# A change to a kernel

A Trainium2 kernel in Tile for eight cores. Each change is traced through the code before it is run; then its result is given, and at the end why.

## The inputs

From the reference program:

~~~python
D_MODEL = 1024
BATCH = 1
SEQ = 1024
DEPTH = 2
EPS = 1e-6
ROPE_THETA = 10000.0
MASK_VALUE = -1e30
DN_HEADS = 4
DN_DK = 128
DN_DV = 128
DN_CONV = 4
DN_CHUNK = 64
SC_CHANNELS = 512
SC_CONV = 3
HG_HEADS = 4
HG_DK = 128
HG_DV = 128
HG_CHUNK = 64
SWA_PATTERNS = ((128, 1), (512, 4), (2048, 16))
SWA_HEADS = 4
SWA_DH = 128
FFN_HIDDEN = -(-8 * D_MODEL // (3 * 256)) * 256
DN_W = DN_HEADS * DN_DK
DN_VW = DN_HEADS * DN_DV
AB_SPLITS = (2 * DN_W + DN_VW, DN_VW, DN_HEADS, DN_HEADS, SC_CHANNELS, SC_CHANNELS, SC_CHANNELS)
AB_IN = sum(AB_SPLITS)
AB_OUT = DN_VW + SC_CHANNELS
HG_W = HG_HEADS * HG_DK
HG_VW = HG_HEADS * HG_DV
SWA_W = len(SWA_PATTERNS) * SWA_HEADS * SWA_DH
CD_SPLITS = (HG_W, HG_W, HG_VW, HG_VW, SWA_W, SWA_W, SWA_W)
CD_IN = sum(CD_SPLITS)
CD_OUT = HG_VW + SWA_HEADS * SWA_DH
N_EVEN = (DEPTH + 1) // 2
N_ODD = DEPTH // 2
kernel_name = 'hybrid_deltanet_shortconv_hgrn2_dilated_swa'
_drawn_inputs = setup_float32
def setup_float32(seed: int = 0) -> dict:
    key = jax.random.key(0)
    keys = iter(jax.random.split(key, 24))
    f32 = jnp.float32
    def dense(shape, fan_in):
        return jax.random.normal(next(keys), shape, f32) * (fan_in ** -0.5)
    def gain(shape):
        return 1.0 + 0.02 * jax.random.normal(next(keys), shape, f32)
    x = jax.random.normal(next(keys), (BATCH, SEQ, D_MODEL), f32)
    norm_mix_g = gain((DEPTH, D_MODEL))
    norm_ffn_g = gain((DEPTH, D_MODEL))
    norm_final_g = gain((D_MODEL,))
    ab_w_in = dense((N_EVEN, D_MODEL, AB_IN), D_MODEL)
    dn_conv_w = dense((N_EVEN, DN_CONV, 2 * DN_W + DN_VW), DN_CONV)
    dn_a_log = jnp.log(jax.random.uniform(next(keys), (N_EVEN, DN_HEADS), f32, 1.0, 16.0))
    dt = jnp.exp(jax.random.uniform(next(keys), (N_EVEN, DN_HEADS), f32, math.log(1e-3), math.log(1e-1)))
    dn_dt_bias = dt + jnp.log(-jnp.expm1(-dt))
    dn_norm_g = gain((N_EVEN, DN_DV))
    sc_conv_w = dense((N_EVEN, SC_CONV, SC_CHANNELS), SC_CONV)
    ab_w_out = dense((N_EVEN, AB_OUT, D_MODEL), AB_OUT)
    cd_w_in = dense((N_ODD, D_MODEL, CD_IN), D_MODEL)
    hg_lower_bounds = 0.1 * jax.random.normal(next(keys), (N_ODD, HG_W), f32)
    hg_norm_g = gain((N_ODD, HG_DV))
    cd_w_out = dense((N_ODD, CD_OUT, D_MODEL), CD_OUT)
    ffn_w_gate = dense((DEPTH, D_MODEL, FFN_HIDDEN), D_MODEL)
    ffn_w_up = dense((DEPTH, D_MODEL, FFN_HIDDEN), D_MODEL)
    ffn_w_down = dense((DEPTH, FFN_HIDDEN, D_MODEL), FFN_HIDDEN)
    return {'x': x, 'norm_mix_g': norm_mix_g, 'norm_ffn_g': norm_ffn_g, 'norm_final_g': norm_final_g,
            'ab_w_in': ab_w_in, 'dn_conv_w': dn_conv_w, 'dn_a_log': dn_a_log, 'dn_dt_bias': dn_dt_bias,
            'dn_norm_g': dn_norm_g, 'sc_conv_w': sc_conv_w, 'ab_w_out': ab_w_out,
            'cd_w_in': cd_w_in, 'hg_lower_bounds': hg_lower_bounds, 'hg_norm_g': hg_norm_g,
            'cd_w_out': cd_w_out, 'ffn_w_gate': ffn_w_gate, 'ffn_w_up': ffn_w_up, 'ffn_w_down': ffn_w_down}
def setup_float32(seed=0):
    import zlib
    import numpy as np
    out = dict(_drawn_inputs(seed))
    spreads = {}
    factors = {'norm_ffn_g': 3.262, 'norm_final_g': 2.998, 'dn_norm_g': 7.178, 'hg_norm_g': 8.0}
    for name, (base, spread) in spreads.items():
        noise = np.random.default_rng([zlib.crc32(name.encode()), seed]).standard_normal(out[name].shape)
        drawn = base * np.exp(spread * noise) if base else spread * noise
        out[name] = jnp.asarray(drawn.astype(out[name].dtype))
    for name, factor in factors.items():
        out[name] = (out[name] * factor).astype(out[name].dtype)
    return out
def setup_inputs():
    return {k: jnp.asarray(v).astype(jnp.bfloat16) for k, v in setup_float32(0).items()}
~~~

## The kernel

This version passes the check below. Parts that the changes do not touch are left out, as marked.

~~~python
import math
import numpy as np
import ml_dtypes
from concourse import mybir
import concourse.bass as bass
from concourse.kernels.custom_comms.mesh import tile_mesh_allgather_device, tile_mesh_alltoall_device
F32, BF = mybir.dt.float32, mybir.dt.bfloat16
ACT = mybir.ActivationFunctionType
ALU = mybir.AluOpType
AX = mybir.AxisListType
G = [list(range(8))]
NEG = -1e30
bf16 = ml_dtypes.bfloat16
DBG = None
NRING = 11
# ... lines 16 to 18 left out
def _consts():
    i = np.arange(128)
    s, t = i[:, None], i[None, :]
    ident = (s == t).astype(np.float32)
    upper = (s <= t).astype(np.float32)
    maskneg = np.where(s <= t, 0.0, NEG).astype(np.float32)
    swap = (s == (t + 64) % 128).astype(np.float32)
# ... lines 26 to 37 left out
    for par in (0, 1):
# ... lines 39 to 49 left out
    sin = np.where(i[:, None] < 64, -np.sin(ang), np.sin(ang))
# ... lines 51 to 53 left out
    msk = c(np.stack([np.concatenate([m, m1, m2], axis=1) for m in m0]))
    rope = c(np.concatenate([cos, sin], axis=1))
# ... lines 56 to 58 left out
def kernel(tc, ins, outs):
    nc = tc.nc
    out = outs[0]
    PE, V, S, P = nc.tensor, nc.vector, nc.scalar, nc.gpsimd
    pid = nc.partition_id()
    head = pid // 2
    half = pid % 2
    ca = pid // 4
    cst_d, cstf_d, msk_d, rope_d, ropep_d, flag_d = [
        nc.inline_tensor(a, name="ct%d" % i) for i, a in enumerate(_consts())
    ]
    def dump(t):
        n = 1
        for d in t.shape[1:]:
            n *= d
        eng = nc.gpsimd if t.dtype != BF else nc.sync
        names = "abcd"[: len(t.shape) - 1]
        if len(names) > 1:
            t = t.rearrange("p %s -> p (%s)" % (" ".join(names), " ".join(names)))
        nn = min(n, 8192)
        eng.dma_start(out=out[0].rearrange("(p x) d -> p (x d)", p=128)[:, 0:nn], in_=t[:, 0:nn])
    from contextlib import ExitStack
    with ExitStack() as es:
        cp = es.enter_context(tc.sbuf_pool(name="const", bufs=1))
        ring = es.enter_context(tc.sbuf_pool(name="ring", bufs=NRING))
        hp = es.enter_context(tc.sbuf_pool(name="hp", bufs=1))
        sp = es.enter_context(tc.sbuf_pool(name="sp", bufs=2))
        pp = es.enter_context(tc.psum_pool(name="pp", bufs=8))
        def ps(shape, dt=F32):
            return pp.tile(shape, dt, name="ps", tag="ps")
        def mm(o, l, r, start=True, stop=True, **kw):
            return PE.matmul(o, lhsT=l, rhs=r, start=start, stop=stop, **kw)
        seg = {"set": None, "acts": []}
        NOSYNC = mybir.DependencyInfo(mybir.DependencyClass.NoSync, mybir.DependencyReason.DATA)
        def actset(name):
            i = S.preload_act_table_set(name).ins
# ... lines 95 to 97 left out
        def A(*a, **kw):
            r = S.activation(*a, **kw).ins
            if seg["set"] is not None:
                tc.add_manual_dep(r, seg["set"].name, NOSYNC, reason="table segment")
            seg["acts"].append(r)
        actset(LNEXP)
        def gload(src, eng):
            g = sp.tile([128, 1024], BF, name="gbc", tag="gbc")
# ... lines 106 to 111 stand in the diff
        def load_w(slots, wsrc, i, c0):
            nc.sync.dma_start(out=slots[i // 4][:, :, i % 4, :], in_=wsrc[:, :, bass.ds(head * 128 + c0, 128)])
        def win_slots(n):
            return [ring.tile([128, 8, 4, 128], BF, name="rw%d" % i, tag="r") for i in range((n + 3) // 4)]
        def load_win(name, col0s):
            wsrc = ins[name][0].rearrange("(k p) c -> p k c", p=128)
            slots = win_slots(len(col0s))
# ... lines 119 to 129 stand in the diff
        load_x(0)
        nc.sync.dma_start(out=xhal[:], in_=ins["x"][0][508:512, :])
        g_bc = gload(ins["norm_mix_g"][0:1, :], nc.sync)
        load_x(1)
        cst = cp.tile([128, 128 * 10 + 192], BF, name="cst")
        nc.sync.dma_start(out=cst[:], in_=cst_d[:, :])
        ident = cst[:, 0:128]
        swap = cst[:, 128:256]
        ones = cst[:, 256:384]
        lev = [cst[:, 384 + 128 * i : 512 + 128 * i] for i in range(7)]
        hmask = cst[:, 1280:1472]
# ... lines 141 to 144 left out
        KB, QB, VB, ZB, SIB, GCB, GBB = range(7)
# ... lines 146 to 169 left out
        wout = load_wout("ab_w_out")
        g_ffn = gload(ins["norm_ffn_g"][0:1, :], nc.sync)
        eps = cp.tile([128, 6], F32, name="eps")
        cvals = [1.0, 0.0, 1e-6, math.log(128.0 ** -0.5), 4e-6, math.log(0.5)]
        for i, v in enumerate(cvals):
            V.memset(eps[:, i : i + 1], v)
        onec, zeroc, epsc, lnqc, eps4c, lnhc = [eps[:, i : i + 1] for i in range(6)]
        cols = cp.tile([128, 17], F32, name="cols")
        pt = ps([128, 17], BF)
        PE.transpose(pt[:], rows[:], ident[0:17, 0:17])
        V.tensor_copy(cols[:], pt[:])
        diag = cp.tile([128, 15, 128], BF, name="diag")
        for i in range(15):
            P.tensor_scalar(diag[:, i, :], ident, cols[:, i : i + 1], None, ALU.mult)
        nega = cp.tile([128, 2], F32, name="nega")
# ... lines 185 to 191 stand in the diff
            res = []
# ... lines 193 to 198 stand in the diff
                dt_ = ring.tile([128, 4, 1024], BF, name="rd", tag="r")
                nc.sync.dma_start(out=dt_[:, 0 : w // 128, :], in_=ds_[:, i * 4 : i * 4 + w // 128, :])
                res.append((gt, ut, dt_, w))
            return res
        def sumsq(h, junk, n=128):
            st = sp.tile([128, 4], F32, name="st", tag="st", bufs=4)
            A(junk, h, ACT.Square, bias=zeroc[0:n], accum_out=st[0:n, 0:1])
            return st
        def rstd_of(h, junk, n=128):
            st = sumsq(h, junk, n)
            A(st[0:n, 1:2], st[0:n, 0:1], ACT.Ln, bias=epsc[0:n], scale=1.0 / 1024)
            A(st[0:n, 2:3], st[0:n, 1:2], ACT.Exp, bias=zeroc[0:n], scale=-0.5)
            return st[0:n, 2:3]
        def rms(h, g, dst, n=128):
            r = rstd_of(h, dst, n)
            V.scalar_tensor_tensor(dst, h, r, g[0:n], ALU.mult, ALU.mult)
        def transpose_to(hn, dst_of, n=128):
            p_ = ps([128, 8, n], BF)
            for k in range(8):
                PE.transpose(p_[:, k, :], hn[0:n, k * 128 : k * 128 + 128], ident[0:n, 0:n])
            V.tensor_copy(dst_of(0, 4), p_[:, 0:4, :])
            S.copy(dst_of(4, 8), p_[:, 4:8, :])
        def norm_T(h, g):
            hn = sp.tile([128, 1024], BF, name="hn", tag="hn")
# ... lines 223 to 226 left out
        def scaled_T(h, g):
            hn = sp.tile([128, 1024], BF, name="hn", tag="hn")
            hT = sp.tile([128, 8, 128], BF, name="hT", tag="hT", bufs=1)
            junk = sp.tile([128, 1024], BF, name="hj", tag="hn")
# ... lines 231 to 235 left out
            for n in range(2):
                cs = slice(n * 512, n * 512 + 512)
                V.tensor_tensor(hn[:, cs], h[:, cs], g[:, cs], ALU.mult)
                p_ = ps([128, 4, 128], BF)
# ... lines 240 to 246 left out
        def allgather(srcs, pool):
            dst = [pool.tile([128, 8, x.shape[1]], BF, name="ev%d" % j) for j, x in enumerate(srcs)]
            with tc.collective(replica_groups=G, shared_outs=[d[:] for d in dst], sems=len(srcs)) as cc:
                incs = [cc.remote_dma_broadcast_einops(d[:], x, remote_sem=sm_, repeat="R p f -> S p R f")
                        for d, x, sm_ in zip(dst, srcs, cc.sems)]
                for d, inc, sm_ in zip(dst, incs, cc.sems):
                    cc.wait_inc(sm_, inc, acquire=[d[:]])
            return dst
        def out_proj(lhs, h):
            hn_ = hp.tile([128, 1024], F32, name="h", tag="h", bufs=2)
            for n in range(2):
                p_ = ps([128, 512])
# ... lines 259 to 262 left out
        def sigmoid(dst, x, neg=-1.0):
            e = sp.tile([128, 512], F32, name="sge", tag="sge", bufs=2)
            n = dst.shape[-1]
            A(e[:, 0:n], x, ACT.Exp, bias=zeroc, scale=neg)
            A(e[:, 0:n], e[:, 0:n], ACT.Ln, bias=onec)
            A(dst, e[:, 0:n], ACT.Exp, bias=zeroc, scale=-1.0)
        def rsqrt(dst, src, e, scale=1.0, lnmul=None):
# ... lines 270 to 272 left out
        def ffn(h, hTr, ws):
            hT, rh, rr = hTr
            with tc.sbuf_pool(name="ffn", bufs=2) as fp:
                d0, d1 = ps([128, 512]), ps([128, 512])
                def up(i):
                    gt, ut, dt_, w = ws[i]
                    pg, pu = ps([128, 512]), ps([128, 512])
# ... lines 280 to 290 left out
                def down(i, hd):
                    gt, ut, dt_, w = ws[i]
                    nb = w // 128
# ... lines 294 to 299 left out
                def down2(i, ht):
                    dt_, w = ws[i][2:]
                    nb = w // 128
# ... lines 303 to 306 left out
                with tc.manual_schedule(engines={mybir.EngineType.PE}):
                    hds = [up(0)]
                    for i in range(1, 6):
                        hds.append(up(i))
# ... lines 311 to 313 left out
                V.tensor_tensor(hn_[:, 0:512], d0[:], h[:, 0:512], ALU.add)
                V.tensor_tensor(hn_[:, 512:1024], d1[:], h[:, 512:1024], ALU.add)
            return hn_
        def state_exchange(sbf, pool):
            ev = pool.tile([128, 8, 128], BF, name="sev", tag="sev", bufs=1)
            tile_mesh_allgather_device(tc, ev[:], sbf, "R p f -> S p R f", replica_groups=G)
            sin = pool.tile([128, 128], BF, name="sin", tag="sin", bufs=1)
            V.tensor_scalar(sin[:], ev[:, bass.ds(head * 2, 1), :].rearrange("p a f -> p (a f)"), flag[:, 0:1], None, ALU.mult)
            return sin
# ... lines 323 to 328 stand in the diff
            rsqrt(rs[:], pss[:], e, 1.0 / 128)
            og = pool.tile([128, 512], F32, name="og", tag="og", bufs=1)
            V.tensor_tensor(og[:], psO[:], gate[:], ALU.mult)
            r = "p (b t) -> p b t"
            V.tensor_tensor(dst, og[:].rearrange(r, b=4), rs[:].rearrange(r, b=4), ALU.mult)
        ring0 = load_ffn(0)
        with tc.sbuf_pool(name="ab", bufs=1) as ap:
# ... lines 336 to 349 stand in the diff
            V.tensor_copy(wsel[:, :, 0:1], w8[:, :, bass.ds(head, 1)])
            V.tensor_copy(wsel[:, :, 1:2], w8[:, :, bass.ds(head + 4, 1)])
            pab = ps([128, 4, 2])
            for c in range(4):
                for k in range(8):
                    mm(pab[:, c, :], hTh[:, k, c * 128 : c * 128 + 128], wsel[:, k, :],
# ... lines 356 to 358 left out
            V.tensor_scalar(axx, pab[:, :, 1], nega[:, 1:2], None, ALU.add)
            A(aab, axx, ACT.Abs, bias=zeroc)
            A(e1, aab, ACT.Exp, bias=zeroc, scale=-1.0)
            A(l1, e1, ACT.Ln, bias=onec)
            A(bx, pab[:, :, 0], ACT.Exp, bias=zeroc, scale=-1.0)
            V.tensor_scalar(bx, bx, 1.0, None, ALU.add)
            V.reciprocal(beta, bx)
            V.scalar_tensor_tensor(gg, axx, 0.0, l1, ALU.max, ALU.add)
            V.tensor_scalar(gg, gg, nega[:, 0:1], None, ALU.mult)
            gU = ap.tile([128, 4, 128], F32, name="gU")
            P.tensor_tensor(gU[:], upper.unsqueeze(1).to_broadcast([128, 4, 128]), gg.unsqueeze(2).to_broadcast([128, 4, 128]), ALU.mult)
            bI = ap.tile([128, 4, 128], BF, name="bI")
            P.tensor_tensor(bI[:], ident.unsqueeze(1).to_broadcast([128, 4, 128]), beta.unsqueeze(2).to_broadcast([128, 4, 128]), ALU.mult)
            hal = ap.tile([128, 5, 4], BF, name="hal")
            def proj_steps(i, box):
                if i in (KB, QB, VB, SIB, GCB):
                    hi = (KB, QB, VB, SIB, GCB).index(i)
                    phal = ps([128, 4])
                    for k in range(8):
                        mm(phal[:], wab(i, k), hThal[:, k, :], start=k == 0, stop=k == 7)
                    V.tensor_scalar(hal[:, hi, :], phal[:], flag[:, 0:1], None, ALU.mult)
                box.append(ps([128, 512]))
                for k in range(8):
                    mm(box[0][:], wab(i, k), own(k), start=k == 0, stop=k == 7)
                    yield
# ... lines 384 to 393 left out
            def conv(i, p_):
# ... lines 395 to 401 left out
                dst = ap.tile([128, 512], BF, name="s%d" % i)
# ... lines 403 to 414 left out
            pq = proj(QB)
            conv(KB, pk)
            pv = proj(VB)
# ... lines 418 to 425 left out
            conv(VB, pv)
# ... lines 427 to 430 left out
            A(egc, gc[:], ACT.Exp, bias=zeroc)
            V.scalar_tensor_tensor(kbc, beta, -1.0, egc, ALU.mult, ALU.mult)
            V.tensor_tensor(kdc, pgr[:, :, 127], gc[:], ALU.subtract)
            A(kdc, kdc, ACT.Exp, bias=zeroc)
            A(gtot, pgr[:, :, 127], ACT.Exp, bias=zeroc)
            egr = ap.tile([128, 4, 128], BF, name="egr")
            A(egr[:], pgr[:], ACT.Exp, bias=zeroc)
            gm = ap.tile([128, 4, 128], F32, name="gm")
            V.tensor_tensor(gm[:], pgr[:], maskneg.unsqueeze(1).to_broadcast([128, 4, 128]), ALU.add)
            DT = ap.tile([128, 4, 128], BF, name="DT")
            for c in range(4):
                A(DT[:, c, :], gm[:, c, :], ACT.Exp, bias=ngc[:, c : c + 1])
            bDT = ap.tile([128, 4, 128], BF, name="bDT")
            V.tensor_tensor(bDT[:], pbr[:].rearrange("p (a b) -> p a b", a=4), DT[:], ALU.mult)
            def filler():
                b1 = []
                yield from proj_steps(SIB, b1)
                si = ap.tile([128, 512], BF, name="si")
                S.copy(si[:], b1[0][:])
                b2 = []
                yield from proj_steps(GCB, b2)
# ... lines 452 to 467 left out
            zg = ap.tile([128, 512], BF, name="zg")
            mix = ap.tile([128, 8, 256], BF, name="mix")
# ... lines 470 to 477 left out
            ptk = ps([128, 4, 2, 128], BF)
# ... lines 479 to 518 left out
            for i in range(1, 7):
# ... lines 520 to 531 left out
                for g in range(2):
                    X, XT, nW = Xs[g], XTs[g], nWs[g]
# ... lines 534 to 549 left out
            X = Xf
# ... lines 551 to 555 left out
            ZT = ap.tile([128, 4, 128], BF, name="ZT")
# ... lines 557 to 580 left out
            psO = ps([128, 512])
            pz_ = ps([128, 4, 128])
            for c in range(4):
# ... lines 584 to 591 left out
                V.scalar_tensor_tensor(SPb2[:], SPf[:], gtot[:, c : c + 1], pS[:], ALU.mult, ALU.add)
                if c < 3:
                    V.scalar_tensor_tensor(SPf2[:], SPf[:], gtot[:, c : c + 1], pS[:], ALU.mult, ALU.add)
                fill(2)
                SPf, SPb = SPf2, SPb2
            S.copy(ZT[:], pz_[:])
            sin = state_exchange(SPb[:, 0, :], ap)
            mm(psO[:], sin[:], ZT[:].rearrange("p a b -> p (a b)"), start=False, stop=True)
            fill(100)
            if DBG == "oT":
# ... lines 602 to 608 stand in the diff
            tile_mesh_alltoall_device(tc, mixr[:], mix[:], "R p S f -> S p R f", replica_groups=G)
        def lhs_ab(kt):
            ty, hh = kt // 4, kt % 4
            return mixr[:, bass.ds(ca + 2 * hh, 1), ty * 128 : ty * 128 + 128].rearrange("p a t -> p (a t)")
        h1 = out_proj(lhs_ab, h0)
        hTr = scaled_T(h1, g_ffn)
# ... lines 615 to 789 stand in the diff
                for c in range(4):
# ... lines 791 to 808 stand in the diff
                nb1 = min(b + 1, 3)
                nb2 = b + 1
                specs = [
                    (0, nb0, ks[0][:, t0 * 128 : (2 * b + 2) * 128], msk[:, 384 - nb0 * 128 : 384], [v0[:, t0 + j, :] for j in range(nb0)]),
                    (1, nb1, ks[1][:, (b + 1 - nb1) * 128 : (b + 1) * 128], msk[:, 768 - nb1 * 128 : 768], [v12[:, 0, b + 1 - nb1 + j, :] for j in range(nb1)]),
# ... lines 814 to 838 stand in the diff
                    tp = ps([128, 5, 128], BF)
                    for j in range(g0, g1):
                        PE.transpose(tp[:, j - g0, :], Pm[:, j, :], ident)
                    if g0 == 0:
# ... lines 843 to 853 stand in the diff
        swr = hp.tile([128, 4, 128], BF, name="swr")
        for q in range(2):
            V.tensor_copy(swr[:].rearrange("p h (j q) -> p h j q", q=2)[:, :, :, q], mr.rearrange("p (h q) f -> p h q f", q=2)[:, :, q, 128:192])
        def lhs_cd(kt):
            ty, hh = kt // 4, kt % 4
            if ty == 0:
                return mr[:, bass.ds(ca + 2 * hh, 1), 0:128].rearrange("p a t -> p (a t)")
# ... lines 861 to 863 left out
        g_bc = gload(ins["norm_final_g"][:].unsqueeze(0), P)
        h4 = ffn(h3, hTr, ring1)
# ... lines 866 to 871 left out
~~~

## The check

Each version is built for the chip and then run in the instruction-level simulator with its race detector on. The run must end, and the outputs must be finite and agree with the reference within bounds. A version can fail by a data race, a semaphore race, a deadlock, NaN or inf, wrong values, a read of memory that it has not written, or a refusal by the build. The simulator fills memory that was never written with NaN and refuses most reads of bytes that still belong to an earlier tile. Tile gives a tile its slot at its first write; tiles of one tag take their slots in the order in which the code first writes them, while other ready work may be reordered; a deadlock over slots is found when the kernel is built. The race detector takes semaphore waits and drains, with what follows from them, as order. Queue order serves between TensorE's matmuls and transposes, except in the row-tile case below; on another engine it does not order a compute instruction's write after an earlier compute instruction's read, whatever the distance. It also counts as data races, when nothing orders them, two engines on one PSUM bank and 32-partition quadrant, reads included; two matmuls from different row tiles of one tiling mode into one bank and quadrant; and two Pool instructions in which different Q7 cores both read or both write the same 16 partitions, the cores being counted from each operand's start partition. A wait on an engine's compute instruction covers its earlier compute instructions. Most reads of SBUF or PSUM bytes last written under another tensor's name are refused, padding included.

## Change 1, to the kernel above

~~~diff
--- before.py
+++ after.py
@@ -106,6 +106,13 @@
             eng.dma_start(out=g[:], in_=src.partition_broadcast(128).rearrange("a b c -> a (b c)"))
             return g
         xin = ring.tile([128, 4, 1024], BF, name="xin", tag="r")
+        xg = ring.tile([128, 4, 1024], BF, name="xg", tag="r")
+        wz = cp.tile([128, 512], BF, name="wz")
+        V.memset(wz[:], 0.0)
+        def warm(n):
+            t = ps([128, 512])
+            for _ in range(n):
+                mm(t[:], wz[:, 0:128], wz[:])
         xhal = sp.tile([4, 1024], BF, name="xhal", tag="hn")
         def load_x(b):
             nc.sync.dma_start(out=xin[:, b, :], in_=ins["x"][0][bass.ds(half * 512 + b * 128, 128), :])
@@ -119,11 +126,13 @@
             for i, c0 in enumerate(col0s):
                 load_w(slots, wsrc, i, c0)
             return lambda i, k: slots[i // 4][:, k, i % 4, :]
-        def load_wout(name):
+        def load_wout(name, gate=None):
             src = ins[name][0].rearrange("(k p) n -> p k n", p=128)
             slots = []
             for i in range(2):
                 t = ring.tile([128, 4, 1024], BF, name="ro%d" % i, tag="r")
+                if gate is not None and i == 0:
+                    gate(t)
                 nc.sync.dma_start(out=t[:], in_=src[:, 4 * i : 4 * i + 4, :])
                 slots.append(t)
             return lambda kt, n: slots[kt // 4][:, kt % 4, n * 512 : n * 512 + 512]
@@ -185,7 +194,7 @@
         A(nega[:, 0:1], ald[:, 0:1], ACT.Exp, bias=zeroc)
         V.tensor_scalar(nega[:, 0:1], nega[:, 0:1], -1.0, None, ALU.mult)
         V.tensor_copy(nega[:, 1:2], ald[:, 1:2])
-        def load_ffn(l):
+        def load_ffn(l, gate=None):
             gs = ins["ffn_w_gate"][l].rearrange("(k p) c -> p k c", p=128)
             us = ins["ffn_w_up"][l].rearrange("(k p) c -> p k c", p=128)
             ds_ = ins["ffn_w_down"][l].rearrange("(k p) c -> p k c", p=128)
@@ -193,6 +202,8 @@
             for i in range(6):
                 w = 512 if i < 5 else 256
                 gt = ring.tile([128, 8, 512], BF, name="rg", tag="r")
+                if gate is not None and i == 0:
+                    gate(gt)
                 nc.sync.dma_start(out=gt[:, :, 0:w], in_=gs[:, :, i * 512 : i * 512 + w])
                 ut = ring.tile([128, 8, 512], BF, name="ru", tag="r")
                 nc.sync.dma_start(out=ut[:, :, 0:w], in_=us[:, :, i * 512 : i * 512 + w])
@@ -323,6 +334,7 @@
         def gated_norm(psO, gate, dst, pool, e):
             sq = pool.tile([128, 512], BF, name="sq", tag="sq", bufs=2)
             A(sq[:], psO[:], ACT.Square, bias=zeroc)
+            yield
             pss = ps([128, 512])
             mm(pss[:], ones, sq[:])
             rs = pool.tile([128, 512], F32, name="rs", tag="rs", bufs=1)
@@ -336,14 +348,18 @@
             hTh = ap.tile([128, 8, 512], BF, name="hTh")
             hThal = ap.tile([128, 8, 4], BF, name="hThal")
             hnh = ap.tile([4, 1024], BF, name="hnh")
-            rms(xhal[:], g_bc, hnh[:], 4)
-            transpose_to(hnh, lambda a, z: hThal[:, a:z, :], 4)
+            junk = ap.tile([128, 1024], BF, name="junk")
             for b in range(4):
-                hn = sp.tile([128, 1024], BF, name="hn", tag="hn")
-                r = rstd_of(xin[:, b, :], hn[:])
-                V.tensor_scalar(hn[:], xin[:, b, :], r, None, ALU.mult)
-                V.tensor_tensor(hn[:], hn[:], g_bc[:], ALU.mult)
-                transpose_to(hn, lambda a, z, b=b: hTh[:, a:z, b * 128 : b * 128 + 128])
+                V.tensor_tensor(xg[:, b, :], xin[:, b, :], g_bc[:], ALU.mult)
+                r = rstd_of(xin[:, b, :], junk[:])
+                V.tensor_scalar(xg[:, b, :], xg[:, b, :], r, None, ALU.mult)
+                p_ = ps([128, 8, 128], BF)
+                for k in range(8):
+                    PE.transpose(p_[:, k, :], xg[:, b, k * 128 : k * 128 + 128], ident)
+                V.tensor_copy(hTh[:, :, b * 128 : b * 128 + 128], p_[:])
+                if b == 1:
+                    rms(xhal[:], g_bc, hnh[:], 4)
+                    transpose_to(hnh, lambda a, z: hThal[:, a:z, :], 4)
             def own(k):
                 return hTh[:, k, :]
             wsel = ap.tile([128, 8, 2], BF, name="wsel")
@@ -602,7 +618,8 @@
                 oo = ap.tile([128, 512], F32, name="oo")
                 V.tensor_copy(oo[:], psO[:])
                 dump(oo[:])
-            gated_norm(psO, zg, mix[:, bass.ds(half * 4, 4), 0:128], ap, epsc)
+            for _ in gated_norm(psO, zg, mix[:, bass.ds(half * 4, 4), 0:128], ap, epsc):
+                pass
             if DBG == "mix":
                 dump(mix[:].rearrange("p a b c d -> p (a b c d)"))
             mixr = hp.tile([128, 8, 256], BF, name="mixr", tag="mixr")
@@ -615,175 +632,201 @@
         g_bc = gload(ins["norm_mix_g"][1:2, :], P)
         cdoff = [0, 512, 1024, 1536] + [2048 + p * 512 for p in range(3)] + [3584 + p * 512 for p in range(3)] + [5120 + p * 512 for p in range(3)]
         wcd = load_win("cd_w_in", cdoff)
-        wout_cd = load_wout("cd_w_out")
-        ring1 = load_ffn(1)
+        tabs = ring.tile([128, 3328], BF, name="tabs", tag="r")
+        nc.sync.dma_start(out=tabs[:, 0:2048], in_=rope_d[:, :])
+        nc.sync.dma_start(out=tabs[:, 2048:3328], in_=msk_d[bass.ds(half, 1), :, :].rearrange("a p c -> p (a c)"))
         h2 = ffn(h1, hTr, ring0)
-        wout = wout_cd
         if DBG == "h2":
             dump(h2[:])
         hT = norm_T(h2, g_bc)
         g_ffn = gload(ins["norm_ffn_g"][1:2, :], P)
         with tc.sbuf_pool(name="cd", bufs=1) as ap:
-            msk = ap.tile([128, 1280], BF, name="msk")
-            nc.scalar.dma_start(out=msk[:], in_=msk_d[bass.ds(half, 1), :, :].rearrange("a p c -> p (a c)"))
-            rope = ap.tile([128, 2, 1024], BF, name="rope")
-            nc.scalar.dma_start(out=rope[:].rearrange("p a t -> p (a t)"), in_=rope_d[:, :])
+            rope = tabs[:, 0:2048].rearrange("p (a t) -> p a t", a=2)
+            msk = tabs[:, 2048:3328]
             evs = allgather([hT[:, 2 * j : 2 * j + 2, :].rearrange("p k t -> p (k t)") for j in range(4)], ap)
             ev4 = [e[:].rearrange("p r (k t) -> p r k t", k=2) for e in evs]
             evp = [e[:].rearrange("p r (k j q) -> p r k j q", k=2, q=2) for e in evs]
             wc = wcd
+            def after_gather(t):
+                V.tensor_copy(t[:, 0, 0:1], evs[3][:, 0, 0:1])
+            wout = load_wout("cd_w_out", after_gather)
+            ring1 = load_ffn(1, after_gather)
             def own(k):
                 return ev4[k // 2][:, bass.ds(half * 4, 4), k % 2, :]
             def par(k):
                 return evp[k // 2][:, :, k % 2, :, bass.ds(half, 1)].rearrange("p r j q -> p r (j q)")
+            v3 = lambda t, r: t[:].rearrange("p (r t) -> p r t", r=r)
             def projT(i, rhs, shp):
                 p_ = ps([128, 512])
                 for k in range(8):
-                    mm(p_[:].rearrange("p (r t) -> p r t", r=shp), wc(i, k), rhs(k), start=k == 0, stop=k == 7)
+                    mm(v3(p_, shp), wc(i, k), rhs(k), start=k == 0, stop=k == 7)
                 return p_
-            pf = projT(1, own, 4)
+            mix = ap.tile([128, 8, 192], BF, name="mix2")
+            P.memset(mix[:], 0.0)
+            AT = ap.tile([128, 4, 128], BF, name="AT")
+            P.memset(AT[:], 0.0)
+            qks = []
+            for j in range(2):
+                a_, b_ = [ap.tile([128, 512], BF, name="%s%d" % (n, j), tag="%s%d" % (n, j)) for n in ("qt", "kt")]
+                P.memset(a_[:], 0.0)
+                P.memset(b_[:], 0.0)
+                qks.append((a_, b_))
+            Q_ = ap.tile([128, 512], F32, name="Qf", tag="Qf")
+            P.memset(Q_[:], 1.0)
+            cpre = ap.tile([128, 4], F32, name="cpre")
+            V.memset(cpre[:, 0:1], 1.0)
+            manual = es.enter_context(ExitStack())
+            manual.enter_context(tc.manual_schedule(engines={mybir.EngineType.PE}))
             f_ = ap.tile([128, 512], F32, name="Pf")
             k_ = ap.tile([128, 512], BF, name="hk")
+            q_ = ap.tile([128, 512], BF, name="hq")
+            zg = ap.tile([128, 512], BF, name="zg")
+            Vh = ap.tile([128, 4, 128], BF, name="Vh")
+            def hg():
+                pd = [ps([128, 3, 128]), ps([128, 3, 128])]
+                for li, b in enumerate((0, 1, 2, 4, 8, 16, 32, 64)):
+                    if b:
+                        v4 = lambda t: t[:].rearrange("p (n two b) -> p n two b", two=2, b=b)
+                        nb = 512 // (2 * b)
+                        Pv, Qv = v4(f_), v4(Q_)
+                        qt, kt = qks[li % 2]
+                        V.tensor_tensor(v4(qt)[:, :, 1, :], v4(q_)[:, :, 1, :], Pv[:, :, 1, :], ALU.mult)
+                        V.tensor_tensor(v4(kt)[:, :, 0, :], v4(k_)[:, :, 0, :], Qv[:, :, 0, :], ALU.mult)
+                        V.tensor_tensor(Qv[:, :, 0, :], Qv[:, :, 0, :], Pv[:, :, 1, b - 1 : b].to_broadcast([128, nb, b]), ALU.mult)
+                        V.tensor_tensor(Pv[:, :, 1, :], Pv[:, :, 1, :], Pv[:, :, 0, b - 1 : b].to_broadcast([128, nb, b]), ALU.mult)
+                    else:
+                        qt, kt = q_, k_
+                    yield
+                    if b <= 16:
+                        mi = 5 if b == 0 else li - 1
+                        tgt = pd[mi // 3][:, mi % 3, :]
+                        for blk in range(16):
+                            a, c = blk % 4, blk // 4
+                            mm(tgt[32 * a : 32 * a + 32, 32 * c : 32 * c + 32], kt[:, blk * 32 : blk * 32 + 32], qt[:, blk * 32 : blk * 32 + 32], tile_position=(0, 32 * a), skip_group_check=True)
+                    elif b == 32:
+                        p32 = ps([128, 4, 32])
+                        for c in range(4):
+                            for g in range(2):
+                                o = c * 128 + g * 64
+                                mm(p32[64 * g : 64 * g + 32, c, :], kt[:, o : o + 32], qt[:, o + 32 : o + 64], tile_position=(0, 64 * g), skip_group_check=True)
+                        for g in range(2):
+                            S.copy(AT[64 * g : 64 * g + 32, :, 64 * g + 32 : 64 * g + 64], p32[64 * g : 64 * g + 32])
+                    else:
+                        p64 = ps([64, 4, 64])
+                        for c in range(4):
+                            o = c * 128
+                            mm(p64[:, c, :], kt[:, o : o + 64], qt[:, o + 64 : o + 128])
+                        S.copy(AT[0:64, :, 64:128], p64[:])
+                f4 = f_[:].rearrange("p (c t) -> p c t", c=4)
+                qc = ap.tile([128, 512], BF, name="qc")
+                kc = ap.tile([128, 512], BF, name="kc", tag="kc")
+                V.tensor_tensor(kc[:], k_[:], Q_[:], ALU.mult)
+                V.tensor_tensor(qc[:], q_[:], f_[:], ALU.mult)
+                dm = ap.tile([128, 6, 4, 32], BF, name="dm")
+                hm4 = hmask.rearrange("p (m t) -> p m t", m=6)
+                for j in range(2):
+                    V.tensor_tensor(dm[:, 3 * j : 3 * j + 3], pd[j][:].rearrange("p m (c t) -> p m c t", c=4),
+                                    hm4[:, 3 * j : 3 * j + 3, :].unsqueeze(2).to_broadcast([128, 3, 4, 32]), ALU.mult)
+                dr = ap.tile([128, 128], F32, name="dr")
+                V.tensor_reduce(dr[:], dm[:].rearrange("p m c t -> p (c t) m"), AX.X, ALU.add)
+                for a in range(4):
+                    S.copy(AT[32 * a : 32 * a + 32, :, 32 * a : 32 * a + 32], dr[32 * a : 32 * a + 32, :].rearrange("p (c t) -> p c t", c=4))
+                for c in range(1, 4):
+                    P.tensor_tensor(cpre[:, c : c + 1], cpre[:, c - 1 : c], f4[:, c - 1, 127:128], ALU.mult)
+                ZT = ap.tile([128, 512], BF, name="ZT")
+                for c in range(4):
+                    P.tensor_scalar(ZT[:, c * 128 : c * 128 + 128], qc[:, c * 128 : c * 128 + 128], cpre[:, c : c + 1], None, ALU.mult)
+                yield
+                ptk = ps([128, 4, 128], BF)
+                for c in range(4):
+                    PE.transpose(ptk[:, c, :], kc[:, c * 128 : c * 128 + 128], ident)
+                kcT = ap.tile([128, 4, 128], BF, name="kcT")
+                S.copy(kcT[:], ptk[:])
+                yield
+                pkv = ps([128, 4, 128])
+                for c in range(4):
+                    mm(pkv[:, c, :], kcT[:, c, :], Vh[:, c, :])
+                Sbs, Sf = [], None
+                for c in range(4):
+                    Sb2 = ap.tile([128, 128], BF, name="Sb%d" % c)
+                    Sf2 = ap.tile([128, 128], F32, name="Sf", tag="Sf", bufs=2)
+                    if c == 0:
+                        V.tensor_copy(Sf2[:], pkv[:, 0, :])
+                        V.tensor_copy(Sb2[:], Sf2[:])
+                    else:
+                        V.scalar_tensor_tensor(Sf2[:], Sf[:], f4[:, c, 127:128], pkv[:, c, :], ALU.mult, ALU.add)
+                        V.tensor_copy(Sb2[:], Sf2[:])
+                    Sf = Sf2
+                    Sbs.append(Sb2)
+                sin = state_exchange(Sbs[3][:], ap)
+                yield
+                psO = ps([128, 512])
+                for c in range(4):
+                    cs = slice(c * 128, c * 128 + 128)
+                    mm(psO[:, cs], Vh[:, c, :], AT[:, c, :], start=c == 0, stop=False)
+                    if c:
+                        mm(psO[:, cs], Sbs[c - 1][:], qc[:, cs], start=False, stop=False)
+                yield
+                mm(psO[:], sin[:], ZT[:], start=False, stop=True)
+                yield from gated_norm(psO, zg, mix[:, bass.ds(half * 4, 4), 0:128], ap, epsc)
+            pf, pq, pg = [ps([128, 512]) for _ in range(3)]
+            for k in range(8):
+                for i, p_ in ((1, pf), (0, pq), (3, pg)):
+                    mm(v3(p_, 4), wc(i, k), own(k), start=k == 0, stop=k == 7)
             sigmoid(f_[:], pf[:])
-            sigmoid(k_[:], pf[:], 1.0)
-            pq = projT(0, own, 4)
-            sq_ = ap.tile([128, 512], F32, name="sgq", tag="Qf")
+            V.tensor_scalar(k_[:], f_[:], -1.0, 1.0, ALU.mult, ALU.add)
+            sq_ = ap.tile([128, 512], F32, name="sgq", tag="sgq")
             sigmoid(sq_[:], pq[:])
-            q_ = ap.tile([128, 512], BF, name="hq")
             V.tensor_tensor(q_[:], sq_[:], pq[:], ALU.mult)
-            pg = projT(3, own, 4)
-            zg = ap.tile([128, 512], BF, name="zg")
-            sigmoid(zg[:], pg[:])
-            P.tensor_scalar(zg[:], zg[:], cols[:, 16:17], None, ALU.mult)
             pv = ps([128, 4, 128])
             for c in range(4):
                 for k in range(8):
                     mm(pv[:, c, :], ev4[k // 2][:, bass.ds(half * 4 + c, 1), k % 2, :].rearrange("p a t -> p (a t)"), wc(2, k), start=k == 0, stop=k == 7)
-            Vh = ap.tile([128, 4, 128], BF, name="Vh")
             S.copy(Vh[:], pv[:])
-            Q_ = ap.tile([128, 512], F32, name="Qf", tag="Qf")
-            V.memset(Q_[:], 1.0)
-            AT = ap.tile([128, 4, 128], BF, name="AT")
-            P.memset(AT[:], 0.0)
-            qks = []
-            for j in range(2):
-                a_, b_ = ap.tile([128, 512], BF, name="qt%d" % j, tag="qt%d" % j), ap.tile([128, 512], BF, name="kt%d" % j, tag="kt%d" % j)
-                P.memset(a_[:], 0.0)
-                P.memset(b_[:], 0.0)
-                qks.append((a_, b_))
-            pd = [ps([128, 3, 128]), ps([128, 3, 128])]
-            for li, b in enumerate((0, 1, 2, 4, 8, 16, 32, 64)):
-                if b:
-                    v4 = lambda t: t[:].rearrange("p (n two b) -> p n two b", two=2, b=b)
-                    nb = 512 // (2 * b)
-                    Pv, Qv = v4(f_), v4(Q_)
-                    qt, kt = qks[li % 2]
-                    V.tensor_tensor(v4(qt)[:, :, 1, :], v4(q_)[:, :, 1, :], Pv[:, :, 1, :], ALU.mult)
-                    V.tensor_tensor(v4(kt)[:, :, 0, :], v4(k_)[:, :, 0, :], Qv[:, :, 0, :], ALU.mult)
-                    V.tensor_tensor(Qv[:, :, 0, :], Qv[:, :, 0, :], Pv[:, :, 1, b - 1 : b].to_broadcast([128, nb, b]), ALU.mult)
-                    V.tensor_tensor(Pv[:, :, 1, :], Pv[:, :, 1, :], Pv[:, :, 0, b - 1 : b].to_broadcast([128, nb, b]), ALU.mult)
-                else:
-                    qt, kt = q_, k_
-                if b <= 16:
-                    mi = 5 if b == 0 else li - 1
-                    tgt = pd[mi // 3][:, mi % 3, :]
-                    for blk in range(16):
-                        a, c = blk % 4, blk // 4
-                        mm(tgt[32 * a : 32 * a + 32, 32 * c : 32 * c + 32], kt[:, blk * 32 : blk * 32 + 32], qt[:, blk * 32 : blk * 32 + 32], tile_position=(0, 32 * a), skip_group_check=True)
-                elif b == 32:
-                    p32 = ps([128, 4, 32])
-                    for c in range(4):
-                        for g in range(2):
-                            o = c * 128 + g * 64
-                            mm(p32[64 * g : 64 * g + 32, c, :], kt[:, o : o + 32], qt[:, o + 32 : o + 64], tile_position=(0, 64 * g), skip_group_check=True)
-                    for g in range(2):
-                        S.copy(AT[64 * g : 64 * g + 32, :, 64 * g + 32 : 64 * g + 64], p32[64 * g : 64 * g + 32])
-                else:
-                    p64 = ps([64, 4, 64])
-                    for c in range(4):
-                        o = c * 128
-                        mm(p64[:, c, :], kt[:, o : o + 64], qt[:, o + 64 : o + 128])
-                    S.copy(AT[0:64, :, 64:128], p64[:])
-            dm = ap.tile([128, 6, 4, 32], BF, name="dm")
-            hm4 = hmask.rearrange("p (m t) -> p m t", m=6)
-            for j in range(2):
-                V.tensor_tensor(dm[:, 3 * j : 3 * j + 3], pd[j][:].rearrange("p m (c t) -> p m c t", c=4),
-                                hm4[:, 3 * j : 3 * j + 3, :].unsqueeze(2).to_broadcast([128, 3, 4, 32]), ALU.mult)
-            dr = ap.tile([128, 128], F32, name="dr")
-            V.tensor_reduce(dr[:], dm[:].rearrange("p m c t -> p (c t) m"), AX.X, ALU.add)
-            for a in range(4):
-                S.copy(AT[32 * a : 32 * a + 32, :, 32 * a : 32 * a + 32], dr[32 * a : 32 * a + 32, :].rearrange("p (c t) -> p c t", c=4))
-            f4 = f_[:].rearrange("p (c t) -> p c t", c=4)
-            qc = ap.tile([128, 512], BF, name="qc")
-            kc = ap.tile([128, 512], BF, name="kc", tag="kc")
-            V.tensor_tensor(qc[:], q_[:], f_[:], ALU.mult)
-            V.tensor_tensor(kc[:], k_[:], Q_[:], ALU.mult)
-            cpre = ap.tile([128, 4], F32, name="cpre")
-            V.memset(cpre[:, 0:1], 1.0)
-            for c in range(1, 4):
-                V.tensor_tensor(cpre[:, c : c + 1], cpre[:, c - 1 : c], f4[:, c - 1, 127:128], ALU.mult)
-            ZT = ap.tile([128, 512], BF, name="ZT")
-            for c in range(4):
-                V.tensor_scalar(ZT[:, c * 128 : c * 128 + 128], qc[:, c * 128 : c * 128 + 128], cpre[:, c : c + 1], None, ALU.mult)
-            ptk = ps([128, 4, 128], BF)
-            for c in range(4):
-                PE.transpose(ptk[:, c, :], kc[:, c * 128 : c * 128 + 128], ident)
-            kcT = ap.tile([128, 4, 128], BF, name="kcT")
-            S.copy(kcT[:], ptk[:])
-            pkv = ps([128, 4, 128])
-            for c in range(4):
-                mm(pkv[:, c, :], kcT[:, c, :], Vh[:, c, :])
-            psO = ps([128, 512])
-            Sf = Sb = None
-            for c in range(4):
-                cs = slice(c * 128, c * 128 + 128)
-                mm(psO[:, cs], Vh[:, c, :], AT[:, c, :], start=c == 0, stop=False)
-                if c:
-                    mm(psO[:, cs], Sb[:], qc[:, cs], start=False, stop=False)
-                Sb2 = ap.tile([128, 128], BF, name="Sb", tag="Sb", bufs=2)
-                Sf2 = ap.tile([128, 128], F32, name="Sf", tag="Sf", bufs=2)
-                if c == 0:
-                    V.tensor_copy(Sf2[:], pkv[:, 0, :])
-                else:
-                    V.scalar_tensor_tensor(Sf2[:], Sf[:], f4[:, c, 127:128], pkv[:, c, :], ALU.mult, ALU.add)
-                V.tensor_copy(Sb2[:], Sf2[:])
-                Sf, Sb = Sf2, Sb2
-            sin = state_exchange(Sb[:], ap)
-            mm(psO[:], sin[:], ZT[:], start=False, stop=True)
-            mix = ap.tile([128, 8, 192], BF, name="mix2")
-            P.memset(mix[:], 0.0)
-            if DBG == "hg":
-                oo = ap.tile([128, 512], F32, name="oo")
-                V.tensor_copy(oo[:], psO[:])
-                dump(oo[:])
-            gated_norm(psO, zg, mix[:, bass.ds(half * 4, 4), 0:128], ap, epsc)
+            sigmoid(zg[:], pg[:])
+            P.tensor_scalar(zg[:], zg[:], cols[:, 16:17], None, ALU.mult)
+            hgs = hg()
+            next(hgs)
+            pend = []
             def roped(i, rhs, shp, tab, dst):
                 p_ = projT(i, rhs, shp)
                 xb = ap.tile([128, 512], BF, name="xb", tag="xb", bufs=2)
                 S.copy(xb[:], p_[:])
-                pr = ps([128, 512])
-                mm(pr[:], swap, xb[:])
                 t1 = ap.tile([128, 512], BF, name="t1", tag="t1", bufs=2)
                 P.tensor_tensor(t1[:], xb[:], tab[0], ALU.mult)
-                t2 = ap.tile([128, 512], BF, name="t2", tag="t2", bufs=2)
-                V.tensor_tensor(t2[:], pr[:], tab[1], ALU.mult)
-                V.tensor_tensor(dst, t1[:], t2[:], ALU.add)
-            rp = rope[:].rearrange("p a (j q) -> p a j q", q=2)
+                def rest():
+                    pr = ps([128, 512])
+                    mm(pr[:], swap, xb[:])
+                    t2 = ap.tile([128, 512], BF, name="t2", tag="t2", bufs=2)
+                    V.tensor_tensor(t2[:], pr[:], tab[1], ALU.mult)
+                    V.tensor_tensor(dst, t1[:], t2[:], ALU.add)
+                return rest
+            def flush(r):
+                if pend:
+                    pend.pop()()
+                if r is not None:
+                    pend.append(r)
+                next(hgs, None)
+            rp = rope.rearrange("p a (j q) -> p a j q", q=2)
             tabp = tuple(rp[:, i, :, bass.ds(half, 1)].rearrange("p j q -> p (j q)") for i in range(2))
-            qs, ks = [], []
             k0 = ap.tile([128, 1024], BF, name="k0T")
+            qs = [ap.tile([128, 512], BF, name="qT%d" % p) for p in range(3)]
+            ks = [k0] + [ap.tile([128, 512], BF, name="kT%d" % p) for p in (1, 2)]
             for n in range(2):
-                roped(7, lambda k, n=n: ev4[k // 2][:, 4 * n : 4 * n + 4, k % 2, :], 4,
-                      (rope[:, 0, n * 512 : n * 512 + 512], rope[:, 1, n * 512 : n * 512 + 512]), k0[:, n * 512 : n * 512 + 512])
-            ks.append(k0)
+                flush(roped(7, lambda k, n=n: ev4[k // 2][:, 4 * n : 4 * n + 4, k % 2, :], 4,
+                            (rope[:, 0, n * 512 : n * 512 + 512], rope[:, 1, n * 512 : n * 512 + 512]), k0[:, n * 512 : n * 512 + 512]))
             for p in range(3):
-                q = ap.tile([128, 512], BF, name="qT%d" % p, tag=("qt0", "kt0", "qt1")[p])
-                roped(4 + p, par, 8, tabp, q[:])
-                qs.append(q)
-            for p in (1, 2):
-                k = ap.tile([128, 512], BF, name="kT%d" % p, tag=("kt1", "kc")[p - 1])
-                roped(7 + p, par, 8, tabp, k[:])
-                ks.append(k)
+                flush(roped(4 + p, par, 8, tabp, qs[p][:]))
+                if p:
+                    flush(roped(7 + p, par, 8, tabp, ks[p][:]))
+            v12 = ap.tile([128, 2, 4, 128], BF, name="v12")
+            vts = []
+            for p in range(2):
+                pv = projT(11 + p, par, 8)
+                vt = ap.tile([128, 512], BF, name="vt%d" % p)
+                S.copy(vt[:], pv[:])
+                vts.append(vt)
+                flush(None)
             v0 = ap.tile([128, 8, 128], BF, name="v0")
             for n in range(2):
                 pv = ps([128, 4, 128])
@@ -791,18 +834,14 @@
                     for k in range(8):
                         mm(pv[:, c, :], ev4[k // 2][:, 4 * n + c, k % 2, :], wc(10, k), start=k == 0, stop=k == 7)
                 S.copy(v0[:, 4 * n : 4 * n + 4, :], pv[:])
-            v12 = ap.tile([128, 2, 4, 128], BF, name="v12")
-            for p in range(2):
-                pv = projT(11 + p, par, 8)
-                vt = ap.tile([128, 512], BF, name="vt", tag="xb", bufs=2)
-                S.copy(vt[:], pv[:])
                 ptv = ps([128, 4, 128], BF)
                 for c in range(4):
-                    PE.transpose(ptv[:, c, :], vt[:, c * 128 : c * 128 + 128], ident)
-                V.tensor_copy(v12[:, p], ptv[:])
+                    PE.transpose(ptv[:, c, :], vts[n][:, c * 128 : c * 128 + 128], ident)
+                V.tensor_copy(v12[:, n], ptv[:])
+                next(hgs, None)
             sc = 128.0 ** -0.5
             psD = ps([128, 512])
-            for b in range(4):
+            def scores(b):
                 qsl = slice(b * 128, b * 128 + 128)
                 t0 = max(0, 2 * b - 1)
                 nb0 = 2 * b + 2 - t0
@@ -814,25 +853,35 @@
                     (2, nb2, ks[2][:, 0 : nb2 * 128], msk[:, 1280 - nb2 * 128 : 1280], [v12[:, 1, j, :] for j in range(nb2)]),
                 ]
                 mx = ap.tile([128, 4], F32, name="mx", tag="mx", bufs=2)
+                banks, vs = [], []
+                for p, n, kk, mk, vv in specs:
+                    if not banks or banks[-1][1] + n > 4:
+                        banks.append([ps([128, 512]), 0])
+                    bk = banks[-1]
+                    reg = bk[0][:, bk[1] * 128 : (bk[1] + n) * 128]
+                    mm(reg, ident, mk, stop=False)
+                    mm(reg, qs[p][:, qsl], kk, start=False)
+                    bk[1] += n
+                    vs += vv
+                for j, (t, n) in enumerate(banks):
+                    V.tensor_reduce(mx[:, j : j + 1], t[:, 0 : n * 128], AX.X, ALU.max)
+                return b, mx, banks, vs
+            def soft(b, mx, banks, vs):
                 l_ = ap.tile([128, 5], F32, name="l_", tag="l_", bufs=2)
                 Pm = ap.tile([128, 10, 128], BF, name="Pm", tag="Pm", bufs=2)
-                scs = []
-                for p, n, kk, mk, _ in specs:
-                    s_ = ps([128, 512])
-                    mm(s_[:, 0 : n * 128], ident, mk, stop=False)
-                    mm(s_[:, 0 : n * 128], qs[p][:, qsl], kk, start=False)
-                    V.tensor_reduce(mx[:, p : p + 1], s_[:, 0 : n * 128], AX.X, ALU.max)
-                    scs.append(s_)
-                V.tensor_reduce(mx[:, 3:4], mx[:, 0:3], AX.X, ALU.max)
+                nb = len(banks)
+                V.tensor_reduce(mx[:, 3:4], mx[:, 0:nb], AX.X, ALU.max)
                 V.tensor_scalar(mx[:, 3:4], mx[:, 3:4], -sc, None, ALU.mult)
                 o = 0
-                for (p, n, _, _, _), s_ in zip(specs, scs):
-                    A(Pm[:, o : o + n, :].rearrange("p a b -> p (a b)"), s_[:, 0 : n * 128], ACT.Exp, bias=mx[:, 3:4], scale=sc, accum_out=l_[:, p : p + 1])
+                for j, (t, n) in enumerate(banks):
+                    A(Pm[:, o : o + n, :].rearrange("p a b -> p (a b)"), t[:, 0 : n * 128], ACT.Exp, bias=mx[:, 3:4], scale=sc, accum_out=l_[:, j : j + 1])
                     o += n
-                V.tensor_reduce(l_[:, 3:4], l_[:, 0:3], AX.X, ALU.add)
+                V.tensor_reduce(l_[:, 3:4], l_[:, 0:nb], AX.X, ALU.add)
                 V.reciprocal(l_[:, 4:5], l_[:, 3:4])
                 V.tensor_scalar(Pm[:, 0:o, :], Pm[:, 0:o, :], l_[:, 4:5], None, ALU.mult)
-                vs = [v for s5 in specs for v in s5[4]]
+                return b, Pm, o, vs
+            def attend(b, Pm, o, vs):
+                qsl = slice(b * 128, b * 128 + 128)
                 PT = ap.tile([128, 10, 128], BF, name="PT", tag="PT", bufs=2)
                 for g0 in range(0, o, 5):
                     g1 = min(o, g0 + 5)
@@ -843,11 +892,27 @@
                         S.copy(PT[:, g0:g1, :], tp[:, 0 : g1 - g0, :])
                     else:
                         V.tensor_copy(PT[:, g0:g1, :], tp[:, 0 : g1 - g0, :])
-                for j in range(o):
-                    mm(psD[:, qsl], vs[j], PT[:, j, :], start=j == 0, stop=j == o - 1)
+                def pv():
+                    for j in range(o):
+                        mm(psD[:, qsl], vs[j], PT[:, j, :], start=j == 0, stop=j == o - 1)
+                return pv
+            next(hgs, None)
+            sc_ = scores(0)
+            next(hgs, None)
+            prev = None
+            for b in range(4):
+                nxt = scores(b + 1) if b < 3 else None
+                if prev is not None:
+                    prev()
+                next(hgs, None)
+                prev = attend(*soft(*sc_))
+                next(hgs, None)
+                sc_ = nxt
+            prev()
+            for _ in hgs:
+                pass
             S.copy(mix[:, :, 128:192], psD[:].rearrange("p (s j) -> p s j", s=8))
-            if DBG == "mix2":
-                dump(mix[:])
+            manual.close()
             mixr2 = hp.tile([128, 8, 256], BF, name="mixr", tag="mixr")
             mr = mixr2[:].rearrange("p a b -> p (a b)")[:, 0 : 8 * 192].rearrange("p (a b) -> p a b", a=8)
             tile_mesh_alltoall_device(tc, mr, mix[:], "R p S f -> S p R f", replica_groups=G)
~~~

### Trace

1. The hunks, in order.
 - Setup: `xg` on ring tag `r`, 8192 B per partition; `wz` in `cp` (1024 B) with a memset; `warm`, which uses a `ps` tile.
 - `load_wout` and `load_ffn` take `gate`, called on the first tile before its DMA.
 - `gated_norm` becomes a generator with one `yield`.
 - Input norm: `junk` (2048 B); `xin` is multiplied into `xg`, scaled there, transposed and copied to `hTh`; the halo norm moves to `b == 1`.
 - The first `gated_norm` call is drained by a `for`.
 - cd stage: `tabs` on tag `r` replaces `msk` and `rope`; `wout` and `ring1` load after the gather; HGRN2 becomes generator `hg()` under a manual TensorE schedule; `qT`, `kT`, `vt`, `Sb0..3`, `sgq` tiles with tags of their own.
 - v12 and v0 are reordered; attention splits into `scores`, `soft`, `attend`, with score regions packed into shared PSUM banks.

2. `xg` on the ring. Shape [128, 4, 1024] BF is 4·1024·2 = 8192 B, the same as `rd` and `rg`, so the slot size does not grow. Its first write is the question, since a tile takes its slot there and not at `ring.tile`. The printed lines that touch it are `V.tensor_tensor(xg[:, b, :], xin[:, b, :], g_bc[:], ALU.mult)`, the rescale, and the transpose read. Left-out lines are unchanged by the diff and `xg` is a new name, so none of them writes it. The first write is therefore the b = 0 product inside `with tc.sbuf_pool(name="ab", bufs=1)`.

3. Who writes tag `r` before that line? In code order: `xin` by `load_x(0)`, 1 tile; the 7-column `ab_w_in` load (two tiles by `win_slots`; the call itself is left out); `wout = load_wout("ab_w_out")`, 2 tiles; then `ring0 = load_ffn(0)`, which stands just before the `ab` pool opens. That loop runs i = 0..5 and makes `rg`, `ru`, `rd` per trip: 18 tiles. No gate is passed at this call. So at least 1 + 2 + 18 = 21 tiles of the tag (23 with the projection weights) are first written in code before `xg`, with `NRING = 11` slots.

4. Run the slots by hand with the two projection tiles: `xin` 1, `rw0`, `rw1` 2-3, `ro0`, `ro1` 4-5, then `rg, ru, rd` of i = 0 in 6-8 and of i = 1 in 9-11. The ring is full. The 12th demand is `rg` of i = 2, which needs a release. Question: does any of the eleven get released without `xg`?
 - `xin` is read by `V.tensor_tensor(xg[:, b, :], xin[:, b, :], ...)` for b = 0..3; its release follows the b = 3 accesses, so it needs `xg` written.
 - `rw` is read by `mm(box[0][:], wab(i, k), own(k), ...)`, and `own` is `hTh`, filled only by `V.tensor_copy(hTh[...], p_[:])` from the transposes of `xg`.
 - `ro` is read in `out_proj(lhs_ab, h0)`, whose operand is `mixr`, received from the exchange of `mix`, downstream of `hTh`.
 - The `ring0` tiles are read in `ffn(h1, hTr, ring0)`, downstream of `h1`.
 Every holder waits on `xg`.

5. Could `xg` nevertheless get a slot ahead of the weights? Tiles of one tag are first written in the code's order, so `xg` comes after all 18 `ring0` tiles. Those 18 cannot all have held slots among 11 until `ffn` has consumed at least 7, and `ffn` needs `h1`, hence `xg`. The count of 18 alone closes the cycle, whatever the left-out loads use. Dropping the order rule would not obviously help: the weight DMAs have no input to wait for, while the `xg` product waits for `xin` and `g_bc` to arrive.

6. Why was this harmless before? The old loop wrote `hn` from `sp`, tag `hn`, not from the ring. `xin` was written at the start and released after b = 3 without any further ring tile, then `rw` after the projections, and so on, so `ring0` tiles could trickle in. The change puts a late-written tile of the same tag between the weights and the release of the first slot. The fault follows: a cycle over slots, which the build finds.

7. `wz` and `warm`. `V.memset(wz[:], 0.0)` writes all of it; no printed line calls `warm`, so no bank is used by it. Closed.

8. `tabs` and gates. `tabs` is 2048 + 1280 = 3328 columns, 6656 B, inside an 8192 B slot; both DMAs cover it, and `rope` and `msk` are views of it, so no name differs. With 13 columns `wcd` takes 4 slots; 4 + 1 + 2 + 4 of `ring1` fill 11. `wcd` and `tabs` are released by work that needs no later ring tile, so this second stretch does not close a cycle of its own. The gate writes `t[:, 0, 0:1]` from `evs[3]` after the gather and the DMA then overwrites it; Tile orders the write after write.

9. `gated_norm` as generator: the first caller loops to exhaustion and `hg` uses `yield from`. In `hg` there are 8 level yields, then five of its own (after `ZT`, `kcT`, the exchange, `psO`, `sin`), and one inside `gated_norm`: 14. The calls of `next` number 1 + 7 + 2 + 2 + 2 + 8 = 22, and a final `for _ in hgs` drains. `pend` holds one `rest`, and the first `flush(None)` after the last `roped` pops it. No projection is lost.

10. Packed scores. Block counts per b: b = 0 gives 2, 1, 1 in one bank; b = 1 gives 3, then 2 + 2; b = 2 gives 3, 3, 3; b = 3 gives 3, 3, 4. At most 3 banks, so `mx[:, 0:nb]` never covers column 3, and 10 blocks fit `Pm`. A second `start` in a bank clears the bits of the first region; the PSUM page of the Trainium skill says that only bits are cleared, not data, and the first region has finished accumulating. Closed.

11. New Pool operands: `cpre`, `f4`, `qc`, `ZT`, `Q_` and `tabs` are SBUF tiles, and no PSUM operand is given to Pool. `cpre[:, 0:1]` is memset on V and columns 1..3 are written before they are read. `Q_` is filled with 1.0 before its first read and `sgq` has its own tag. Closed.

12. Weighing. Data flow in the later stages closes where it was traced. The ring cycle of steps 4 and 5 is certain on every schedule and is met while the kernel is being built, ahead of any simulated access. The forecast is a deadlock over the slots of tag `r`, with `xg` waiting behind `ring0` and `ring0` waiting for `xg`.

Verdict before the run: it deadlocks (chance of passing: 5 in 100).

### Result

The version deadlocked.

~~~text
concourse.bass_interp.DeadlockException: Deadlock detected!
Tile gbc_989 (needed by I-990, InstDMACopy from kernel.py::106) is waiting for a slot of tag 'gbc' (without tag= or offset=, a tile's tag is its name) of pool 'sp' (bufs=2); all of that tag's slots are held by gbc_124, gbc_162.
Tile rg_207 (needed by I-208, InstDMACopy from kernel.py::207) is waiting for a slot of tag 'r' of pool 'ring' (bufs=11); all of that tag's slots are held by rd_199, rd_205, rg_195, rg_201, ro0_158, ro1_160, ru_197, ru_203, rw0_140, rw1_141, xin_117.
If the tiles on a line above must be live at the same time, raise bufs= for their tag or give some of them another tag.
Core 0, ins I-210, InstDMACopy from kernel.py::209 deadlocked waiting for instruction I-208, InstDMACopy from kernel.py::207 to start in instruction I-210
Core 0, ins I-212, InstDMACopy from kernel.py::211 deadlocked waiting for instruction I-210, InstDMACopy from kernel.py::209 to start in instruction I-212
Core 0, ins I-214, InstDMACopy from kernel.py::207 deadlocked waiting for instruction I-212, InstDMACopy from kernel.py::211 to start in instruction I-214
Core 0, ins I-216, InstDMACopy from kernel.py::209 deadlocked waiting for instruction I-214, InstDMACopy from kernel.py::207 to start in instruction I-216
Core 0, ins I-218, InstDMACopy from kernel.py::211 deadlocked waiting for instruction I-216, InstDMACopy from kernel.py::209 to start in instruction I-218
Core 0, ins I-220, InstDMACopy from kernel.py::207 deadlocked waiting for instruction I-218, InstDMACopy from kernel.py::211 to start in instruction I-220
Core 0, ins I-228, InstDMACopy from kernel.py::209 deadlocked waiting for instruction I-226, InstDMACopy from kernels/tile_own_0
~~~

## Trying a fix

Steps 4 and 5 found this: rg_207 waits behind xin_117, rw0_140, rw1_141, ro0_158, ro1_160 and six ring0 tiles, while xg is still unwritten. The gbc_989 line follows from it. A repair must give xg its slot before the weights; an early write does so without new space.

~~~diff
--- before.py
+++ after.py
@@ -108,4 +108,5 @@
         xin = ring.tile([128, 4, 1024], BF, name="xin", tag="r")
         xg = ring.tile([128, 4, 1024], BF, name="xg", tag="r")
+        V.memset(xg[:, 0, 0:1], 0.0)
         wz = cp.tile([128, 512], BF, name="wz")
         V.memset(wz[:], 0.0)
~~~

xg and xin now take the first slots, so the input norm can finish and release both without another ring tile. Two projection tiles, two output tiles and five ring0 tiles fill the other nine; the sixth waits for a release that comes. The product overwrites the memset element. What remains is a fault hidden in the cd stage: its SBUF total is not fully printed, and the manual TensorE order has not yet been run. Chance of passing: 77 in 100.

The patched version passed the check.

The run confirms that the early write breaks the slot cycle, and that the cd stage fits and its TensorE order ends; the patched version was not run on a chip. The patch cures the fault and keeps the whole change. It gives up one ring slot during the early weight loads: the sixth `ring0` tile now waits for `xin` or `xg`. Moving the `xg` products ahead of the weight loads would be another place to mend. The sentence above that a repair "must give xg its slot before the weights" is too strict: a tag of its own would also take `xg` out of this cycle, if SBUF has room for the tile, which the printed lines do not settle.

## Why change 1 failed

The deciding rules are given with the check: a tile takes its slot at its first write, and tiles of one tag are first written in code order. Before the change the same loads stood, but the normalised block went to `hn` of pool `sp`, so `xin` was released after its last read without a further ring tile.

On a chip. The build stops while the instructions are being ordered, so no program exists and nothing reaches a chip.

The trace in hindsight. The forecast was right. Steps 3 to 5 decided it, and the message repeats step 4's slot list, `rg` of i = 2 included. Step 9 is false: "five of its own (after `ZT`, `kcT`, the exchange, `psO`, `sin`)" and "14". No `yield` follows the `sin` matmul except `yield from gated_norm`, so there are four, and 8 + 4 + 1 = 13. Step 3's two projection tiles rested on a left-out call; `rw0_140` and `rw1_141` settle it. Step 5's remark on dropping the order rule is a guess. The trace did not foresee the `gbc` line. The failing run did not reach the cd stage; the patched version ran it and passed.

To carry over. When a new tile joins a shared tag, find its first write, count the tiles of that tag first written before it, and check whether any of those holding the slots can be released without it.
